# A change to a kernel

A Trainium2 kernel in raw Bass. Each change is traced through the code before it is run; then its result is given, and at the end why.

## The inputs

From the reference program:

~~~python
D_MODEL = 1024
BATCH = 1
SEQ = 256
DEPTH = 2
HEAD_DIM = 64
Q_BLOCK = 128
NSA_HEADS = 8
NSA_KV_HEADS = 2
CMP_LEN = 32
CMP_STRIDE = 16
CMP_HIDDEN = 256
SLC_LEN = 64
SLC_TOPN = 16
NSA_WINDOW = 512
FORCE_SCORE = 1e4
SB_HEADS = 4
SWA_HEADS = 4
SWA_KV_HEADS = 2
SWA_WINDOW = 128
NUM_BUCKETS = 32
MAX_DISTANCE = 128
N_BIAS_HEADS = NSA_HEADS + SWA_HEADS
D_FF = 2816
NORM_EPS = 1e-6
NEG_INF = -1e30
N_BRANCHES = 3
SPLIT_SIZES = (
    NSA_HEADS * HEAD_DIM,
    NSA_KV_HEADS * HEAD_DIM, NSA_KV_HEADS * HEAD_DIM,
    NSA_KV_HEADS * HEAD_DIM, NSA_KV_HEADS * HEAD_DIM,
    NSA_KV_HEADS * HEAD_DIM, NSA_KV_HEADS * HEAD_DIM,
    3 * NSA_HEADS,
    SB_HEADS * HEAD_DIM, SB_HEADS * HEAD_DIM, SB_HEADS * HEAD_DIM,
    SWA_HEADS * HEAD_DIM, SWA_KV_HEADS * HEAD_DIM, SWA_KV_HEADS * HEAD_DIM,
    N_BRANCHES * D_MODEL,
)
D_IN = sum(SPLIT_SIZES)
SPLIT_POINTS = tuple(int(p) for p in np.cumsum(SPLIT_SIZES)[:-1])
GRID_W = 64
CTX_LEN = 256
EPS = 1e-6
def setup_inputs(seed=0):
    out = dict(first_inputs(seed))
    for name, value in second_inputs(seed + 1).items():
        if name != "x":
            out[name + "_2"] = value
    return out
def setup_inputs(seed=0):
    import zlib
    import numpy as np
    out = dict(_drawn_inputs(seed))
    spreads = {}
    factors = {'ffn1_norm': 3.906,
     'mix_norm': 3.49,
     'nsa_q_norm': 8.0,
     'nsa_k_norm': 8.0,
     'swa_q_norm': 8.0,
     'swa_k_norm': 8.0,
     'swa_sinks': 62.592,
     'ffn2_norm': 4.733,
     'norm_mix_g_2': 4.305,
     'norm_mlp_g_2': 25.041,
     'hy_conv_b_2': 4.547,
     'attn_sink_2': 8.0,
     'final_g_2': 20.576,
     'ret_log_rate_2': 27.712,
     'od_w_in_2': 8.0,
     'od_w_out_2': 8.0}
    for name, (base, spread) in spreads.items():
        noise = np.random.default_rng([zlib.crc32(name.encode()), seed]).standard_normal(out[name].shape)
        drawn = base * np.exp(spread * noise) if base else spread * noise
        out[name] = jnp.asarray(drawn.astype(out[name].dtype))
    for name, factor in factors.items():
        out[name] = (out[name] * factor).astype(out[name].dtype)
    return out
~~~

## The kernel

This version passes the check below. Parts that the changes do not touch are left out, as marked.

~~~python
import concourse.bass as bass
from concourse import mybir
from contextlib import ExitStack
import numpy as np
F32 = mybir.dt.float32
F32R = mybir.dt.float32r
ALU = mybir.AluOpType
ACT = mybir.ActivationFunctionType
AX = mybir.AxisListType
NEG = -1e30
EPS = 1e-6
MARKS = []
DEBUG = None
DBG_NC = None
class Queue:
    def __init__(self, sem):
        self.sem, self.items, self.n, self.seen = sem, [], 0, {}
    def wait(self, *after):
        for token in after:
            if isinstance(token, list):
                self.wait(*token)
            elif token is not None and self.seen.get(token[0].name, 0) < token[1]:
                self.seen[token[0].name] = token[1]
                self.items.append((None, token))
    def put(self, instruction, *after):
        self.wait(*after)
        self.items.append((instruction, None))
    def op(self, instruction, *after):
        self.wait(*after)
# ... lines 30 to 32 left out
    def dma(self, instruction, sem, *after):
        self.wait(*after)
        self.items.append((instruction, (sem[0], 16)))
        sem[1] += 16
        return (sem[0], sem[1])
    def last(self):
        return (self.sem, self.n)
    def run(self, eng):
        for instruction, token in self.items:
            if instruction is None:
                eng.wait_ge(token[0], token[1])
            elif token is None:
                instruction(eng)
            else:
                instruction(eng).then_inc(token[0], token[1])
# ... lines 48 to 63 left out
    blk = np.kron(np.eye(2), np.full((64, 64), 1 / 64)).astype(np.float32)
# ... lines 65 to 115 left out
AHEAD = 3
LOW = AHEAD * (2048 + 4096) + 8192
HIGH = 53200 - LOW
def build(nc, t, out):
    ctx = ExitStack()
    with ctx:
# ... lines 122 to 126 left out
        mem = dict(f=plain, r=rounded,
                   banks=[ctx.enter_context(nc.psum_tensor(f"bank{i}", [128, 512], F32)) for i in range(8)],
                   flat=nc.dram_tensor("bias_rows", [12, 128 * 512], F32, kind="Internal"))
# ... lines 130 to 152 left out
def program(t, out, mem, sem, order):
    queues = {n: Queue(sem(f"s_{n}")) for n in ("pe", "act", "dve", "pool", "sp")}
    pe, act, dve, pool, sp = (queues[n] for n in ("pe", "act", "dve", "pool", "sp"))
    MARKS.clear()
    def dump(name, ap, n):
        if DEBUG is not None and order is not None:
# ... lines 159 to 163 left out
            tk = load(d, ap, [sem("dbg_" + name), 0], [q.last() for q in (pe, act, dve, pool)])
            for q in (pe, act, dve, pool, sp):
                q.wait(tk)
    def mark(name):
        MARKS.append((name, sum(1 for x in pe.items if x[0])))
        if DEBUG is not None and order is not None and not name.startswith("  "):
# ... lines 170 to 173 left out
            tk = load(d.rearrange("p (c n) -> p c n", c=8)[:, :, 0:w_], X[:, :, 0:w_], [sem("dbg_" + name), 0], [q.last() for q in (pe, act, dve, pool)])
            for q in (pe, act, dve, pool, sp):
                q.wait(tk)
    banks, flat = mem["banks"], mem["flat"]
# ... lines 178 to 185 left out
    RAW, SPLIT, HS = 0, AHEAD * 2048, AHEAD * (2048 + 4096)
    top, END = [LOW], LOW + HIGH
# ... lines 188 to 200 left out
    freed = [None] * 8
# ... lines 202 to 210 left out
    def load_raw(m):
# ... lines 212 to 214 left out
        for lo, hi, off, n, k, src in parts:
            dst = raw[lo:hi, off:off + n]
            if callable(k):
                dst = k(dst)
            elif k > 1:
                dst = dst.rearrange("p (k n) -> p k n", k=k)
            units[m] = sp.dma(lambda e, dst=dst, src=src: e.dma_start(dst, src), slot_sem[i], raw_free[i])
    def split_raw(m):
# ... lines 223 to 225 left out
        i, ready = m % AHEAD, units[m]
# ... lines 227 to 245 left out
    class Unit:
        def __init__(self, parts, width, kind="split"):
            held[0] = False
            bring_more()
            self.m, self.kind = taken[0], kind
            taken[0] += 1
            plan.append((parts, width, kind))
            self.i = self.m % AHEAD
            if order is not None:
                self.ready = units[self.m]
            else:
                self.ready = None
            self.width = width
            self.raw = words(RAW + 2048 * self.i, width)
# ... lines 260 to 272 left out
        for src, n in parts:
# ... lines 274 to 285 left out
    def fence():
        tokens = [q.last() for q in (pe, act, dve, pool)]
        for q in (pe, act, dve, pool):
            q.wait(tokens)
        return tokens
    def mms(steps, *after):
        pe.wait(*after)
        for s in steps[:-1]:
            pe.put(lambda e, s=s: e.matmul(s[0], s[1], s[2], start=s[3], stop=s[4]), *s[5:])
        s = steps[-1]
        return pe.op(lambda e: e.matmul(s[0], s[1], s[2], start=s[3], stop=s[4]), *s[5:])
# ... lines 297 to 305 left out
    def split_sums(tiles, *after):
        n = len(tiles[0][1])
        pe.wait(*after)
# ... lines 309 to 312 left out
    def transposes(steps, *after):
        pe.wait(*after)
# ... lines 315 to 318 left out
    def a_act(o, i, f, *after, bias=0.0, scale=1.0, accum=None):
        if accum is None:
            return act.op(lambda e: e.activation(o, i, f, bias=bias, scale=scale), *after)
        return act.op(lambda e: e.activation(o, i, f, bias=bias, scale=scale, accum_out=accum), *after)
    def a_copy(o, i, *after, scale=1.0):
        return act.op(lambda e: e.activation(o, i, ACT.Copy, scale=scale), *after)
    def tt(q, o, a, b, op, *after):
        return q.op(lambda e: e.tensor_tensor(o, a, b, op), *after)
    def ts(q, o, a, s1, s2, op0, op1, *after):
        if op1 is None:
            return q.op(lambda e: e.tensor_scalar(o, a, s1, None, op0), *after)
        return q.op(lambda e: e.tensor_scalar(o, a, s1, s2, op0, op1), *after)
    def stt(o, a, s, b, op0, op1, *after):
        return dve.op(lambda e: e.scalar_tensor_tensor(o, a, s, b, op0, op1), *after)
# ... lines 333 to 336 left out
    def load(dst, src, s, *after):
        return sp.dma(lambda e: e.dma_start(dst, src), s, *after)
    def split(hi_f, hi, lo, src, *after, q=None):
        k = a_copy(hi, src, *after)
        return [k, tt(q or dve, lo, src, hi_f, ALU.subtract, k, *after)]
    def rsqrt(r, m, tmp, *after):
        k = a_act(r, m, ACT.Sqrt, *after, bias=epsc)
        k = recip(r, r, k)
        k = tt(dve, tmp, r, r, ALU.mult, k, *after)
        k = stt(tmp, m, EPS, tmp, ALU.add, ALU.mult, k)
# ... lines 347 to 352 left out
    ones, ones1024, ones512 = take(128), take(128), take(128)
    cols = take(360)
    sinks, asinks, lrate = take(8), take(8), take(8)
    epsc, onec, spare, nsinks, nasinks = take(1), take(1), take(1), take(8), take(8)
# ... lines 357 to 360 left out
    X = grid(take(4096), c=8)
    rstd, sqs, sqt, ntmp = [None], [None], [None, None], [None, None]
    def scratch(n):
        rstd[0] = take(n)
# ... lines 365 to 367 left out
        return top[0]
    BASE = top[0]
    PHASE = scratch(256)
    HSf = seen(HS, 8192).rearrange("p (a c n) -> p a c n", a=2, c=8)
    HSr = split_words(HS, 8192).rearrange("p (a c n) -> p a c n", a=2, c=8)
    def hx(k, lo, hi):
        return HSr[:, 0, k, lo:hi], HSr[:, 1, k, lo:hi]
# ... lines 375 to 378 left out
    s_ph = [[sem(f"s_phase{i}"), 0] for i in range(2)]
    setup_at = top[0]
    top[0] = PHASE + 22 * 512 + 1024 + 512
    onehot = take(1024)
    relb = [take(128) for _ in range(4)]
    rrow = [take(512) for _ in range(4)]
    R = [take(128) for _ in range(3)]
    cc = grid(take(16), c=8)
    zero = take(160)
    CH = top[0]
# ... lines 389 to 396 stand in the diff
        return row(R[tile][at:at + n, :], src, s_vec[tile], act if tile == 0 else sp)
    c_tok = load(base, t["c_base"], s_c)
    xin = grid(take(2048), c=2)
    xsq = grid(take(2048), c=8)
    s_x1 = [sem("s_x1"), 0]
    x_tok = [load(xin[:, i:i + 1, :], t["x"][:, i * 128:i * 128 + 128, :].rearrange("b p d -> p b d"), s)
             for i, s in enumerate((s_x, s_x1))]
    sp.wait(x_tok)
    hold()
# ... lines 406 to 422 left out
    for name in ("nsa_q_norm", "swa_q_norm", "nsa_k_norm", "swa_k_norm", "hy_freq_2", "hy_b1_2", "hy_b2_2"):
        place[name] = 240 + at
        n = t[name].shape[0]
        for half in range(2):
            row(R[2][at:at + n, half * 64:half * 64 + 64], t[name], s_vec[2])
        at += n
    nrows = [120, 96, at]
    row(sinks, t["swa_sinks"].rearrange("l h -> (l h)").partition_broadcast(128), s_row)
    row(asinks, t["attn_sink_2"].rearrange("l h -> (l h)").partition_broadcast(128), s_row)
    row(lrate, t["ret_log_rate_2"].rearrange("l a h -> (l a h)").partition_broadcast(128), s_row)
    row(relx[0:32, :], t["rel_bias"], s_row)
    vec_tok = [(v[0], v[1]) for v in s_vec]
    row_tok = row(onehot[0:33, :], t["c_onehot"], s_row)
    k1 = pool.op(lambda e: e.memset(ones, 1.0))
    k2 = pool.op(lambda e: e.memset(ones1024, 1.0 / 1024))
    k3 = pool.op(lambda e: e.memset(ones512, 1.0 / 512))
    k4 = pool.op(lambda e: e.memset(epsc, EPS))
    k5 = pool.op(lambda e: e.memset(relx[32:33, :], 1.0), k4)
    pool.op(lambda e: e.memset(onec, 1.0), k5)
    def col(name, i=0, n=1):
        j = place[name] + i
        return cols[:, j:j + n]
# ... lines 445 to 448 left out
        freed[i] = k = d_copy(cols[:, r * 120:r * 120 + nrows[r]], b[:, 0:nrows[r]], k)
        return k
    def turn_in(src, o, toks, squares=None):
        for tile in range(2):
            for g in range(2):
                b, i, fr = bank()
                k = transposes([(b[:, j * 128:j * 128 + 128], src[:, tile, (4 * g + j) * 128:(4 * g + j + 1) * 128])
                                for j in range(4)], fr, toks[tile])
                part = (slice(4 * g, 4 * g + 4), slice(o + tile * 128, o + tile * 128 + 128))
                if squares is None:
                    freed[i] = (a_copy if g else d_copy)(X[:, part[0], part[1]], grid(b[:, :], c=4), k)
                else:
                    freed[i] = k = d_copy(X[:, part[0], part[1]], grid(b[:, :], c=4), k)
# ... lines 462 to 474 stand in the diff
        emitted[0] = 1
    def prepare():
        ka = a_act(lrate, lrate, ACT.Exp, row_tok)
        columns(1)
        k = columns(2)
        k = ts(dve, col("nsa_q_norm", 0, 4), col("nsa_q_norm", 0, 4), 0.125, None, ALU.mult, None, k)
        ts(dve, nsinks, sinks, -1.0, None, ALU.mult, None, row_tok)
        ts(dve, nasinks, asinks, -1.0, None, ALU.mult, None)
        ts(dve, lrate, lrate, -1.0, None, ALU.mult, None, ka)
        ka = a_act(cc[:, :, 0], col("c_2", 0, 8), ACT.Silu, k)
        ka = a_act(cc[:, :, 1], col("c_ctx_2", 0, 8), ACT.Silu)
# ... lines 486 to 489 left out
        ka = split(*ch, cc.rearrange("p k a -> p (k a)"), ka)
        chf, clf = (grid(seen(CH + 16 * a, 16), c=8) for a in range(2))
        a_copy(A4[:, :, 0:2], chf, ka, k)
# ... lines 493 to 496 left out
        pe.wait(k)
    flat_tok = [None] * 4
    def relative():
        rb_free = [None] * 4
        for h in range(12):
# ... lines 502 to 506 left out
            k = mms([(b[:, :], lhs[0:33, :], onehot[0:33, half:half + 512], True, True)], k, row_tok, fr)
            rb_free[h % 4] = k
            freed[i] = k = a_copy(rrow[h % 4], b[:, :], k, flat_tok[h % 4])
            dst = flat[h, :].rearrange("(p n) -> p n", n=512)
            flat_tok[h % 4] = act.dma(lambda e, dst=dst, h=h: e.dma_start(dst, rrow[h % 4]), s_flat[h % 4], k)
            if h % 4 == 3:
                yield
    def chain(*steps):
        for g in steps:
# ... lines 516 to 523 stand in the diff
            c = self.c
            s, acc = self.sq[c % 2], self.acc
            k = a_act(s, X[:, c, self.lo:self.hi], ACT.Square, token, self.free[c % 2])
            if c == 1:
                a_act(spare, epsc, ACT.Sqrt)
            if c == 0:
                self.free[0] = self.sum = pool.op(lambda e: e.tensor_copy(acc, s), k, sums_done[0])
            elif c < 7:
                self.free[c % 2] = self.sum = tt(pool, acc, acc, s, ALU.add, k, self.sum)
# ... lines 533 to 538 stand in the diff
            self.k = mms([(b, ones1024, self.sq[1], False, True)], self.k)
            return self.k
        def finish(self):
            return root(self.lo, self.hi, self.flush())
    def root(lo, hi, *after):
        r = rstd[0][:, lo:hi]
# ... lines 545 to 550 stand in the diff
        def finish(self):
            return root(0, 512, self.b.flush(), self.a.flush())
    class Context:
        def __init__(self):
            top[0] = PHASE + 22 * 512 + 1024
            self.cin = grid(take(2048), c=2)
            self.st = Stats(256, 512, ([take(256), take(256)], take(256)))
            f = [q.last() for q in (pe, act, dve, pool)]
            self.tok = load(self.cin, t["ctx_2"].rearrange("b (c p) d -> p (b c) d", p=128), s_x, f)
        def steps(self):
            for _ in range(3):
                yield
            yield from turn_in(self.cin, 256, [self.tok] * 2)
            k = [act.last(), dve.last()]
            for c in range(8):
# ... lines 566 to 573 stand in the diff
        if not isinstance(st, Known):
            fence()
        k = st.finish()
        r = rstd[0]
        n = st.hi - st.lo
        res = []
        tf = [None, None]
        for c in range(8):
            tmp = ntmp[c % 2][:, 0:n]
            hi_f, hi, lo = HSf[:, 0, c, 0:n], HSr[:, 0, c, 0:n], HSr[:, 1, c, 0:n]
            kk = []
            for s in range(n // 256):
                ss = slice(256 * s, 256 * s + 256)
                kk.append(stt(tmp[:, ss], X[:, c, ss], w(c, s), r[:, ss], ALU.mult, ALU.mult, k, tf[c % 2]))
            if shift is None:
                kk = split(hi_f, hi, lo, tmp, kk, q=pool if c % 2 else dve)
            else:
                ka = [a_act(hi[:, 256 * s:256 * s + 256], tmp[:, 256 * s:256 * s + 256], ACT.Identity, kk[s],
                            bias=shift(c, s)) for s in range(n // 256)]
                kk = ka + [stt(lo[:, 256 * s:256 * s + 256], tmp[:, 256 * s:256 * s + 256], shift(c, s),
                               hi_f[:, 256 * s:256 * s + 256], ALU.add, ALU.subtract, ka[s]) for s in range(n // 256)]
            tf[c % 2] = kk
# ... lines 596 to 608 stand in the diff
            g = unit(wg, 0, 8, blk * 256, 256)
            bs = [bank(), bank()]
            tiles = [(bs[j][0][:, 0:256], [(g.part(k, j * 128), hx(k, 0, 256), hk[k]) for k in range(8)])
                     for j in range(2)]
            if blk == 0:
                k = split_sums(tiles, bs[0][2], bs[1][2], g.ready)
# ... lines 615 to 621 stand in the diff
            for j in range(2):
                b, i, fr = bs[j]
# ... lines 624 to 636 stand in the diff
                u = unit(wd, k0, kn, blk * 256, 256)
                for j in range(2):
                    k = split_sum(bs[j][0][:, 0:256],
                                  [(u.part(kk, j * 128), (hr[:, k0 + kk, :], lr[:, k0 + kk, :]), hidk[k0 + kk])
                                   for kk in range(kn)], bs[j][2], u.ready, first=k0 == 0, last=k0 == 16)
                    if k0 == 16:
                        b, i, fr = bs[j]
                        o = blk * 2 + j
                        freed[i] = ko = stt(X[:, o, 0:256], b[:, 0:256], 0.5, X[:, o, 0:256], ALU.mult, ALU.add, k)
# ... lines 646 to 649 left out
                if filler is not None and not (blk == 3 and k0 == 16):
                    next(filler, None)
        if filler is not None:
            assert next(filler, None) is None
        return st
    def ada(l):
# ... lines 656 to 659 left out
        for blk in range(25):
            todo = rest
            if blk < 24:
# ... lines 663 to 668 left out
                k = accumulate(b[:, 0:256], pairs, fr, u.ready)
                ka = a_copy(tmp[blk % 2][0:4, :], b[0:4, 0:256], k, tf[blk % 2])
                u.free(k)
                rest = (blk, b, i, ka)
            if todo is not None:
# ... lines 674 to 679 left out
                bias = col("ada_b_2", l * 48 + 2 * n, 2).unsqueeze(2).to_broadcast([128, 2, 2])
# ... lines 681 to 683 left out
        stt(gm[:, 0:8, :], mods[:, 8:16, :], 1.0,
            col("norm_mix_g_2", l * 8, 8).unsqueeze(2).to_broadcast([128, 8, 2]), ALU.add, ALU.mult, k)
        stt(gm[:, 8:16, :], mods[:, 32:40, :], 1.0,
            col("norm_mlp_g_2", l * 8, 8).unsqueeze(2).to_broadcast([128, 8, 2]), ALU.add, ALU.mult, k)
    def softmax(v, nb, n, sb, st, k, bias, nsink=None, factor=None, ftok=None, bank_i=None, rq=None):
        nm, rs, es = st[:, 0, 0:nb], st[:, 1, 0:nb], st[:, 2, 0:nb]
        src = v
        if bias is not None:
            if rq is None:
                k = tt(dve, sb, v, bias, ALU.add, k, ftok)
            elif len(rq) == 1:
                k = stt(sb, v, rq[0], bias, ALU.mult, ALU.add, k, ftok)
            else:
                k = [stt(sb[:, j, :], v[:, j, :], rq[j], bias[:, j, :], ALU.mult, ALU.add, k, ftok) for j in range(nb)]
            freed[bank_i] = k
            src = sb
        k = dve.op(lambda e: e.tensor_reduce(nm, src, AX.X, ALU.max, negate=True), k)
        if nsink is not None:
            k = tt(dve, nm, nm, nsink, ALU.min, k)
        kx = k
        for j in range(nb):
            k = a_act(sb[:, j, :], src[:, j, :], ACT.Exp, kx, bias=nm[:, j:j + 1], accum=rs[:, j:j + 1])
# ... lines 706 to 717 left out
    def attend(jobs, fill):
# ... lines 719 to 723 left out
        def first(u, s):
# ... lines 725 to 728 left out
            dve.wait(pf[s])
            act.wait(pf[s])
# ... lines 731 to 758 left out
    def mixer(l, st):
        mark(f"mix{l}")
        top[0] = PHASE
# ... lines 762 to 779 left out
        SB = [[T[:, 768 * e + 384 * a:768 * e + 384 * a + 384] for a in range(2)] for e in range(2)]
# ... lines 781 to 786 left out
        hk = rms(st, lambda c, s: col("mix_norm", l * 8 + c))
# ... lines 788 to 794 left out
        def headnorm(dst, b, i, n, k, wcol, res):
# ... lines 796 to 798 left out
            ka = a_act(sq_, b[:, 0:n], ACT.Square, k, hnf[s])
# ... lines 800 to 808 left out
        def queries(dst, b, i, k, wcol, x, res):
# ... lines 810 to 812 left out
            ka = a_act(sq_, b[:, :], ACT.Square, k, hnf[s])
# ... lines 814 to 823 left out
        def project(u, js, fr, b, first=True):
# ... lines 825 to 841 left out
        def stick():
            sbf = [None] * 2
            for j in range(2):
                k, k1, k2, k3 = {}, {}, {}, {}
                bs = [bank(), bank()]
# ... lines 847 to 853 left out
                for e in range(2):
                    L = SB[e][0]
# ... lines 856 to 872 left out
                for e in range(2):
                    lo, L, h = 64 * e, SB[e][0], 2 * j + e
# ... lines 875 to 882 left out
        bs = [bank(), bank()]
# ... lines 884 to 887 left out
        for e, (dst, x) in enumerate(((sq, 0.125), (sk, 1.0))):
# ... lines 889 to 914 left out
        for kv in range(2):
# ... lines 916 to 920 left out
            for g in range(2):
                for par in range(2):
                    lo = par * 64
# ... lines 924 to 970 left out
        freed[i] = gk = a_act(gT, b[0:24, 0:256], ACT.Sigmoid, k, hnf[0])
# ... lines 972 to 975 left out
        freed[i] = hnf[0] = gk = d_copy(gates, grid(b[:, 0:48], c=2), k)
# ... lines 977 to 1011 left out
        freed[i] = vck = a_copy(vc[0:15, :, :], grid(b[0:15, 0:128], c=2), k)
# ... lines 1013 to 1081 left out
        for g in range(2):
            for i_ in range(2):
# ... lines 1084 to 1096 left out
                def close(b, k, g=g, i_=i_):
                    p = slice(g * 64, g * 64 + 64)
                    return keep(b, k, p, slice(6, 8), i_ * 128, 128, grid(b[p, 0:256], c=2))
                lo = 128 * (1 - i_)
                jobs.append(dict(scores=scores, values=vals, nb=2, n=n, after=[s2, wkk],
                                 bias=Tw[:, 2 * g:2 * g + 2, lo:lo + n], ftok=[t_tok, rqk],
# ... lines 1103 to 1106 left out
        top[0] = MARK
        lows[0] = pool
        act.wait(pe.last(), dve.last())
        dve.wait(act.last(), pe.last())
# ... lines 1111 to 1122 left out
        done_ = [q.last() for q in (pe, act, dve)]
        for q in (act, dve, pool):
            q.wait(done_)
        bg4 = bg.rearrange("p (r c) n -> p r c n", r=3)
        sgk = []
        for c in range(4):
            v = bg4[:, :, 2 * c:2 * c + 2, :].rearrange("p r c n -> p r (c n)")
            sgk.append(a_act(v, v, ACT.Sigmoid, bgk[0]))
        dump(f'yh{l}', Yf[:, 0], 2048); dump(f'yl{l}', Yf[:, 1], 2048); dump(f'bg{l}', bg, 6144)
        top[0] = PHASE
# ... lines 1133 to 1136 left out
        for blk in range(4):
            cs = slice(blk * 256, blk * 256 + 256)
# ... lines 1139 to 1145 left out
            for j in range(2):
# ... lines 1147 to 1149 left out
                def branch(dst, k0, kn, *after):
                    return split_sum(dst, [(u.part(k, j * 128), (Yr[:, 0, k, :], Yr[:, 1, k, :]))
                                           for k in range(k0, k0 + kn)], u.ready, *after)
                branch(b[:, 0:256], 0, 4, fr, done_)
                k = branch(b[:, 256:512], 4, 2)
                k2 = branch(b2[:, 0:256], 6, 2, fr2)
                if j == 1:
                    u.free(k2)
                tm = tmp[o % 2]
                k = tt(dve, tm[:, 0, :], b[:, 0:256], bg[:, o, :], ALU.mult, k, tmpf[o % 2], sgk[blk])
                freed[i] = ka = tt(dve, tm[:, 1, :], b[:, 256:512], bg[:, 8 + o, :], ALU.mult)
                freed[i2] = kb = tt(dve, tm[:, 2, :], b2[:, 0:256], bg[:, 16 + o, :], ALU.mult, k2)
                q = pool if o < 6 else dve
                k = tt(q, tm[:, 0, :], tm[:, 0, :], tm[:, 1, :], ALU.add, ka)
# ... lines 1164 to 1170 stand in the diff
            tiles = [(bs[j][0][:, 0:256], [(u.part(k, j * 128), (Mr[:, k, :], Ml[:, k, :]), mk[k]) for k in range(8)])
                     for j in range(2)]
            for j in range(2):
                o = blk * 2 + j
                b, i, fr = bs[j]
                if blk or j:
                    k = split_sum(*tiles[j], fr, u.ready) if blk else k
                else:
                    k = split_sums(tiles, fr, bs[1][2], u.ready)
                freed[i] = ko = tt(dve, X[:, o, 0:256], b[:, 0:256], X[:, o, 0:256], ALU.add, k)
# ... lines 1181 to 1185 left out
    def modnorm(st, l, which):
        return rms(st, lambda c, s: GM[l][:, 8 * which + c, s:s + 1],
                   lambda c, s: MODS[l][:, 24 * which + c, s:s + 1])
    def residual(b, k, o, l, which, seqs):
        for s in range(seqs):
            cs = slice(256 * s, 256 * s + 256)
            k2 = stt(X[:, o, cs], b[:, cs], MODS[l][:, 16 + 24 * which + o, s:s + 1], X[:, o, cs],
                     ALU.mult, ALU.add, k)
        return k2
    def mlp(l, st, seqs):
        mark(f"mlp{l}")
        top[0] = PHASE2
# ... lines 1198 to 1201 left out
        hk = modnorm(st, l, 1)
        rtf = [None, None]
        st = Stats(0, n)
        hfree = None
        for half in range(seqs):
            hidk = []
            for blk in range(part // 2):
                u = unit(t["mlp_w1_2"][l], 0, 8, (half * part + blk * 2) * 128, 256)
                bs = [bank(), bank()]
                tiles = [(bs[j][0][:, 0:n], [(u.part(k, j * 128), hx(k, 0, n), hk[k]) for k in range(8)])
                         for j in range(2)]
                if half + blk == 0:
                    k = split_sums(tiles, bs[0][2], bs[1][2], u.ready)
                for j in range(2):
                    c = blk * 2 + j
                    b, i, fr = bs[j]
                    if half + blk:
                        k = split_sum(*tiles[j], fr, u.ready)
                    r = rt[c % 2]
                    freed[i] = k2 = a_act(r, b[:, 0:n], ACT.Relu, k, rtf[c % 2])
# ... lines 1222 to 1225 left out
            for blk in range(4):
                bs = [bank(), bank()]
                for k0 in range(0, part, 8):
                    u = unit(t["mlp_w2_2"][l], half * part + k0, 8, blk * 256, 256)
                    for j in range(2):
                        b, i, fr = bs[j]
                        k = split_sum(b[:, 0:n], [(u.part(kk, j * 128), (hr[:, k0 + kk, :], lr[:, k0 + kk, :]), hidk[k0 + kk])
                                                  for kk in range(8)], fr, u.ready, first=k0 == 0, last=k0 == part - 8)
                        if k0 == part - 8:
                            freed[i] = ko = residual(b, k, blk * 2 + j, l, 1, seqs)
                            if half == seqs - 1:
                                st.add(ko)
                    if half == seqs - 1 and blk == 3 and k0 == part - 8:
                        hold()
                    u.free(k)
            hfree = k
        return st
    def even(st):
# ... lines 1244 to 1251 stand in the diff
        keep_at = top[0]
        CE = take(128 + 512 + 1024)
# ... lines 1254 to 1260 stand in the diff
        V = grid(take(512), c=4)
        cu_at = top[0]
        CU = [take(512) for _ in range(2)]
        cuf = [None] * 2
        x1 = grid(take(1024), c=2)
        CD = words(BASE, 2308)
        cm, sm, cmT, smT = (grid(CD[:, 512 * a:512 * a + 512], c=2) for a in range(4))
        zf, ex = CD[:, 2048:2304], CD[:, 2304:2308]
# ... lines 1269 to 1277 stand in the diff
            ka = a_copy(r, b[:, 0:256], k, cuf[j % 2], scale=sc)
            freed[i] = kc_ = a_copy(dst[:, 256:512], b[:, 256:512], k, scale=sc)
            def rest():
                b2, i2, fr2 = bank()
                k = mms([(b2[:, 0:256], pair, r, True, True)], ka, fr2, e_tok)
                freed[i2] = k = tt(dve, tb, b2[:, 0:256], sin2, ALU.mult, k, cuf[j % 2], e_tok)
                k1 = tt(dve, dst[:, 0:256], r, cos2, ALU.mult, ka)
                cuf[j % 2] = k = tt(dve, dst[:, 0:256], dst[:, 0:256], tb, ALU.add, k1, k)
# ... lines 1286 to 1289 left out
        for jj in range(2):
            u = paired(w, 1536, 4, 2 * jj, 2)
            bs = [bank(), bank()]
            tiles = [(bs[j][0][:, :], [(u.part(k, j * 128), hx(k, 0, 512), hk[k]) for k in range(8)]) for j in range(2)]
            if jj == 0:
                k = split_sums(tiles, bs[0][2], bs[1][2], u.ready)
            for j in range(2):
                b, i, fr = bs[j]
                if jj:
                    k = split_sum(*tiles[j], fr, u.ready)
                if rest is not None:
# ... lines 1301 to 1305 left out
        k = split_sum(b[:, :], [(u.part(k, 0), hx(k, 0, 512)) for k in range(8)], fr, u.ready)
# ... lines 1307 to 1321 left out
        def convolve():
            for part, blk in ((1, 0), (2, 0), (1, 1), (2, 1), (0, 0), (0, 1)):
                u = unit(w, 0, 8, part * 512 + blk * 256, 256)
                for jj in range(2):
# ... lines 1326 to 1328 left out
                    k = split_sum(b[:, :], [(u.part(k, jj * 128), hx(k, 0, 512)) for k in range(8)], fr, u.ready)
# ... lines 1330 to 1332 left out
                    freed[i] = ka = a_copy(cu, b[:, :], k, cuf[c % 2])
                    k = ts(dve, o, cu, col("conv_w", 12 + c), col("hy_conv_b_2", c), ALU.mult, ALU.add, ka, ck.get("x1", None))
                    o2, cu2 = o.rearrange("p (s n) -> p s n", s=2), cu.rearrange("p (s n) -> p s n", s=2)
                    k = stt(o2[:, :, 1:256], cu2[:, :, 0:255], col("conv_w", c), o2[:, :, 1:256], ALU.mult, ALU.add, k)
                    k = stt(o2[:, :, 0:255], cu2[:, :, 1:256], col("conv_w", 24 + c), o2[:, :, 0:255], ALU.mult, ALU.add, k)
# ... lines 1338 to 1345 left out
        def keep(k, c, q0, n, src):
# ... lines 1347 to 1410 left out
        def taps():
# ... lines 1412 to 1414 left out
            act.wait(f)
            dve.wait(f)
# ... lines 1417 to 1423 left out
            for tile in range(2):
                for d in range(2):
# ... lines 1426 to 1428 left out
                    ka = a_act(tw[d], dec[:, d, :], ACT.Exp, k0, tf[d], scale=ex[:, tile:tile + 1])
# ... lines 1430 to 1474 left out
        for q_ in (act, dve, pool):
            q_.wait(f)
        top[0] = keep_at
# ... lines 1478 to 1491 left out
        for s in range(2):
            for kc_ in range(2):
                Z = Zf[kc_]
                for a, m in enumerate((cm, sm)):
# ... lines 1496 to 1504 left out
                k3 = tt(dve, yim, Z[:, 1, :], hre, ALU.mult)
                k2 = tt(dve, tmpw, Z[:, 0, :], him, ALU.mult, k1)
                zff[kc_] = yk[s] = tt(dve, yim, yim, tmpw, ALU.subtract, k3, k2)
        for s in range(2):
            ss = slice(s * 256, s * 256 + 256)
            for j in range(4):
                b, i, fr = bank()
                js = slice(j * 128, j * 128 + 128)
                k = accumulate(b[:, 0:256], [(Yf[s][:, kc_, js], cmT[:, kc_, :]) for kc_ in range(2)]
                               + [(Yf[s][:, 2 + kc_, js], smT[:, kc_, :]) for kc_ in range(2)], fr, yk[s])
                freed[i] = k = stt(z[:, j, ss], z[:, j, ss], col("hy_bias_2", j), b[:, 0:256], ALU.mult, ALU.add, k, zk)
# ... lines 1516 to 1518 left out
        for q_ in (act, dve, pool):
            q_.wait(pe.last())
        wo = t["ev_w_out_2"][0]
        st = Stats(0, 512)
        for blk in range(4):
            cs = slice(blk * 256, blk * 256 + 256)
# ... lines 1525 to 1530 left out
            bs = [bank(), bank()]
            tiles = [(bs[j][0][:, :], [(u.part(4 + k, j * 128), (Yar[:, k, :], Yal[:, k, :]), kept) for k in range(4)]
                      + [(u.part(k, j * 128), (Yhr[:, k, :], Yhl[:, k, :]), yhk) for k in range(4)]) for j in range(2)]
            if blk == 0:
                k = split_sums(tiles, bs[0][2], bs[1][2], u.ready)
            for j in range(2):
                o = blk * 2 + j
                b, i, fr = bs[j]
                if blk:
                    k = split_sum(*tiles[j], fr, u.ready)
# ... lines 1541 to 1546 left out
    def odd(st):
        mark("odd")
        top[0] = PHASE2
        CO = take(2048 + 1024 + 256)
        cs_ = [(CO[:, 1024 * d:1024 * d + 512], CO[:, 1024 * d + 512:1024 * d + 1024]) for d in range(2)]
        dist = [CO[:, 2048 + 512 * d:2560 + 512 * d] for d in range(2)]
        mask = [CO[:, 3072 + 128 * d:3200 + 128 * d] for d in range(2)]
        Y = grid(take(4096), c=16)
        kr = grid(take(1024), c=2)
        qd = [grid(take(512), c=2) for _ in range(2)]
        kd = [grid(take(1024), c=2) for _ in range(2)]
        V = grid(take(2048), c=4)
        G = [grid(take(1024), c=4) for _ in range(2)]
        Ds = [take(512) for _ in range(2)]
        A = grid(take(1024), c=4)
# ... lines 1562 to 1573 stand in the diff
        rot, sc, pv, gated, dused = [pe.last(), dve.last(), pool.last()], [], [], [], [[], []]
        act.wait(pool.last())
        dve.wait(act.last(), pool.last())
        pool.wait(act.last(), dve.last())
        for h in range(4):
            act.wait(rot, pv, gated)
            dve.wait(sc)
            u = unit(w, 0, 8, 1024 + h * 256, 256)
            bs = [bank(), bank()]
            k = split_sums([(bs[c][0][:, :], [(u.part(k, c * 128), hx(k, 0, 512), hk[k]) for k in range(8)])
                            for c in range(2)], bs[0][2], bs[1][2], u.ready)
            for c in range(2):
                b, i, fr = bs[c]
                freed[i] = kb = a_copy(kr[:, c, :], b[:, :], k, scale=1.0 / 16)
# ... lines 1588 to 1590 left out
            for c in range(2):
                k = split_sum(b[:, c * 256:c * 256 + 256], [(u.part(k, c * 128), hx(k, 0, 256), hk[k]) for k in range(8)],
                              fr, u.ready)
            freed[i] = ka = a_copy(qr, grid(b[:, :], c=2), k)
            u.free(k)
            dks = []
            for d in range(2):
                dk = a_act(Ds[d], dist[d], ACT.Exp, o_tok, dused[d], scale=lrate[:, d * 4 + h:d * 4 + h + 1])
                diag = Ds[d][:, 384 * d:384 * d + 128]
                dks.append(tt(dve, diag, diag, mask[d], ALU.mult, dk))
            rk = []
            for d in range(2):
                co, si = cs_[d]
                for src, dst, n, kk in ((qr, qd[d], 256, ka), (kr, kd[d], 512, kb)):
                    k1 = tt(dve, dst[:, 0, :], src[:, 0, :], co[:, 0:n], ALU.mult, kk, o_tok)
                    k2 = tt(dve, tr[:, 0:n], src[:, 1, :], si[:, 0:n], ALU.mult, dve.last())
                    k1 = tt(dve, dst[:, 0, :], dst[:, 0, :], tr[:, 0:n], ALU.subtract, k1, k2)
                    k2 = tt(dve, dst[:, 1, :], src[:, 1, :], co[:, 0:n], ALU.mult)
                    k1 = tt(dve, tr[:, 0:n], src[:, 0, :], si[:, 0:n], ALU.mult, k1)
                    k1 = tt(dve, dst[:, 1, :], dst[:, 1, :], tr[:, 0:n], ALU.add, k1, k2)
                rk.append(k1)
            rot, sc = rk, []
            vk = []
            for half in range(2):
                u = unit(w, 0, 8, 2048 + h * 512 + half * 256, 256)
                for t2 in range(2):
                    b, i, fr = bank()
                    for tile in range(2):
                        tok = (2 * t2 + tile) * 128
                        k = split_sum(b[:, tile * 256:tile * 256 + 256],
                                      [(hx(k, tok, tok + 128), u.part(k, 0, 256)) for k in range(8)], fr, u.ready)
# ... lines 1622 to 1625 left out
            def gate_units():
                for d in range(2):
                    for half in range(2):
                        u = unit(w, 0, 8, 4096 + d * 2048 + h * 512 + half * 256, 256)
                        b, i, fr = bank()
                        for e_ in range(2):
                            k = split_sum(b[:, e_ * 256:e_ * 256 + 256],
                                          [(u.part(k, e_ * 128), hx(k, 0, 256)) for k in range(8)], fr, u.ready)
                        freed[i] = kk = a_act(G[d][:, 2 * half:2 * half + 2, :], grid(b[:, :], c=2), ACT.Silu, k)
# ... lines 1635 to 1638 left out
            for d in range(2):
# ... lines 1640 to 1665 left out
                if h == 3 and d == 1:
                    next(gu, None)
                    yk = [split(Yf[:, c:c + 4, :], Yr[:, c:c + 4, :], Yl[:, c:c + 4, :], Y[:, c:c + 4, :], gated, pe.last(), q=pool)
                          for c in (0, 4, 8)]
                ob = []
                for c2 in range(2):
                    b, i, fr = bank()
                    for e_ in range(2):
                        c = c2 * 2 + e_
                        o = b[:, e_ * 256:e_ * 256 + 256]
                        cs = slice(c * 128, c * 128 + 128)
                        full = [jt for jt in range(4) if jt != half_tile]
                        st_ = [(o, V[:, jt, cs], A[:, jt, :], x == 0, False) for x, jt in enumerate(full)]
                        st_.append((o[:, only], V[:, half_tile, cs], A[:, half_tile, only], False, True))
                        pv = k = mms(st_, fr, ak, vk)
                    k2 = a_act(sqb[:, c2 * 2:c2 * 2 + 2, :], grid(b[:, :], c=2), ACT.Square, k, gated)
# ... lines 1682 to 1686 left out
                k = mms([(b[:, 0:256], ones512, sqb[:, 0, :], True, True)], fr, k2)
                freed[i] = kr_ = a_act(rs, b[:, 0:256], ACT.Sqrt, k, dve.last(), bias=epsc)
                kr_ = recip(rs, rs, kr_)
                def tail(d=d, h=h, ob=ob, kr_=kr_, k=k, last=gated):
                    for c2 in range(2):
# ... lines 1692 to 1700 left out
                        else:
                            kp = tt(q, o, o, g, ALU.mult, k2, sk[d])
                            kp = tt(q, yv, yv, o, ALU.add, kp, last)
# ... lines 1704 to 1711 left out
        for q in (act, pool):
            q.wait(dve.last(), pool.last())
        st = Stats(0, 256)
        for blk in range(4):
            bs = [bank(), bank()]
            for k0 in range(0, 16, 8):
                u = unit(t["od_w_out_2"][0], k0, 8, blk * 256, 256)
                for j in range(2):
                    b, i, fr = bs[j]
                    k = split_sum(b[:, 0:256], [(u.part(kk, j * 128), (Yr[:, k0 + kk, :], Yl[:, k0 + kk, :]), yk[k0 + kk])
                                                for kk in range(8)], fr, u.ready, first=k0 == 0, last=k0 == 8)
                    if k0 == 8:
                        freed[i] = ko = residual(b, k, blk * 2 + j, 1, 0, 1)
                        st.add(ko)
                if blk == 3 and k0 == 8:
                    hold()
                u.free(k)
# ... lines 1729 to 1735 stand in the diff
            q.wait(flat_tok)
        st = mixer(l, st)
        context = Context() if l == 1 else None
        st = ffn(l, "ffn2", st, context.steps() if l == 1 else None)
    st = even(Pair(st, context.st))
    st = mlp(0, st, 2)
    st = odd(st)
    st = mlp(1, st, 1)
    mark("final")
    fence()
    k = st.finish()
    top[0] = PHASE2
    O = grid(take(2048), c=2)
    F = grid(take(2048), c=8)
    fk = [stt(F[:, c, :], X[:, c, 0:256], col("final_g_2", c), rstd[0][:, 0:256], ALU.mult, ALU.mult, k) for c in range(8)]
    s_out = [sem("s_out"), 0]
    for tile in range(2):
# ... lines 1753 to 1759 left out
        o_tok = load(out[0, tile * 128:tile * 128 + 128, :], O[:, tile, :], s_out, ks)
    sp.wait(o_tok)
# ... lines 1762 to 1779 left out
~~~

## The check

Each version is built for the chip and then run in the instruction-level simulator with its race detector on. The run must end, and the outputs must be finite and agree with the reference within bounds. A version can fail by a data race, a semaphore race, a deadlock, NaN or inf, wrong values, a read of memory that it has not written, or a refusal by the build. The simulator fills memory that was never written with NaN and refuses most reads of bytes that still belong to an earlier tile.

## Change 1, to the kernel above

~~~diff
--- before.py
+++ after.py
@@ -389,8 +389,8 @@
     ch = take_split(16)
     top[0] = setup_at
     place = {}
-    def row(dst, src, s, q=sp):
-        return q.dma(lambda e: e.dma_start(dst, src), s)
+    def row(dst, src, s, q=sp, *after):
+        return q.dma(lambda e: e.dma_start(dst, src), s, *after)
     s_vec = [[sem(f"s_vec{i}"), 0] for i in range(3)]
     def vec(tile, at, name, src, n):
         place[name] = tile * 120 + at
@@ -462,13 +462,11 @@
                     k = a_act(squares[:, part[0], tile * 128:tile * 128 + 128], X[:, part[0], part[1]], ACT.Square, k)
                 yield k
     pe.wait(c_tok)
-    first = []
-    for n, k in enumerate(turn_in(xin, 0, x_tok, xsq)):
-        first.append(k)
-        if n % 2:
-            tile = slice(n // 2 * 128, n // 2 * 128 + 128)
-            first = [mms([(banks[7][:, tile], ones1024, xsq[:, c, tile], c == 0, c == 7) for c in range(8)], k3, first)]
-    a_act(spare, epsc, ACT.Sqrt, k4)
+    squared = list(turn_in(xin, 0, x_tok, xsq))
+    for i in range(2):
+        tile = slice(128 * i, 128 * i + 128)
+        first = mms([(banks[7][:, tile], ones1024, xsq[:, c, tile], c == 0, c == 7) for c in range(8)],
+                    k3, squared[2 * i:2 * i + 2])
     columns(0)
     if order is not None:
         split_raw(0)
@@ -516,8 +514,8 @@
             yield from g
     sums_done = [None]
     class Stats:
-        def __init__(self, lo, hi, scratch_=None):
-            self.lo, self.hi, self.c = lo, hi, 0
+        def __init__(self, lo, hi, scratch_=None, also=None):
+            self.lo, self.hi, self.c, self.also = lo, hi, 0, also
             self.sq, self.acc = scratch_ or ([v[:, 0:hi - lo] for v in sqt], sqs[0][:, 0:hi - lo])
             self.free, self.sum = [None, sums_done[0]], None
         def add(self, token):
@@ -533,6 +531,8 @@
             else:
                 self.k = k
             self.c += 1
+            if self.also is not None:
+                self.also.add(token)
         def flush(self):
             b = banks[7][:, self.lo:self.hi]
             mms([(b, ones1024, self.acc, True, False)], self.sum, freed[7])
@@ -545,6 +545,22 @@
         freed[7] = k = a_act(r, banks[7][:, lo:hi], ACT.Sqrt, *after, bias=epsc)
         sums_done[0] = k = recip(r, r, k)
         return k
+    class Weighted:
+        def __init__(self, w):
+            self.w, self.hi, self.ready = w, None, []
+        def add(self, token):
+            c = len(self.ready) if self.hi is None else len(self.ready) + 1
+            k = a_act(HSr[:, 0, c, 0:256], X[:, c, 0:256], ACT.Copy, token, scale=self.w(c))
+            self.low()
+            self.hi = k
+            if c == 7:
+                self.low()
+        def low(self):
+            if self.hi is not None:
+                c = len(self.ready)
+                self.ready.append([self.hi, stt(HSr[:, 1, c, 0:256], X[:, c, 0:256], self.w(c), HSf[:, 0, c, 0:256],
+                                                ALU.mult, ALU.subtract, self.hi)])
+                self.hi = None
     class Pair:
         def __init__(self, a, b):
             self.a, self.b, self.lo, self.hi = a, b, 0, 512
@@ -566,8 +582,8 @@
                 self.st.add(k)
                 yield
     class Known:
-        def __init__(self, lo, hi, k):
-            self.lo, self.hi, self.k = lo, hi, k
+        def __init__(self, lo, hi, k, also):
+            self.lo, self.hi, self.k, self.also = lo, hi, k, also
         def finish(self):
             return root(self.lo, self.hi, self.k)
     def rms(st, w, shift=None):
@@ -596,13 +612,18 @@
             res.append(kk)
         sums_done[0] = tf
         return res
+    def weighted(name, l):
+        return Weighted(lambda c: col(f"{name}_norm", l * 8 + c))
     def ffn(l, name, st, filler=None):
         mark(f"{name}{l}")
+        f = [q.last() for q in (pe, act, dve, pool)]
         wg, wu, wd = (t[f"{name}_w_{n}"][l] for n in ("gate", "up", "down"))
         top[0] = PHASE
         hf, hr, lr = (grid(a, c=22) for a in take_split(22 * 256))
         sg = grid(take(4 * 256), c=4)
-        hk = rms(st, lambda c, s: col(f"{name}_norm", l * 8 + c))
+        hk = st.also.ready
+        for q in (act, dve, pool):
+            q.wait(f)
         sgf = [None] * 4
         hidk = [None] * 22
         for blk in range(11):
@@ -615,7 +636,13 @@
             else:
                 for j in range(2):
                     k = split_sum(*tiles[j], bs[j][2], g.ready)
+            if blk == 0:
+                r, rk = rstd[0][:, 0:256], st.finish()
             g.free(k)
+            gk = []
+            for j in range(2):
+                s = (blk * 2 + j) % 4
+                gk.append(tt(dve, sg[:, s, :], bs[j][0][:, 0:256], r, ALU.mult, k, rk, sgf[s]))
             if filler is not None:
                 next(filler, None)
             u = unit(wu, 0, 8, blk * 256, 256)
@@ -624,13 +651,14 @@
                 c = blk * 2 + j
                 k = split_sum(b[:, 256:512], [(u.part(k, j * 128), hx(k, 0, 256)) for k in range(8)], u.ready)
                 s = c % 4
-                ka = a_act(sg[:, s, :], b[:, 0:256], ACT.Silu, k, sgf[s])
-                freed[i] = kd = tt(dve, sg[:, s, :], sg[:, s, :], b[:, 256:512], ALU.mult, ka)
+                ka = a_act(sg[:, s, :], sg[:, s, :], ACT.Silu, gk[j])
+                ka = tt(pool, sg[:, s, :], sg[:, s, :], r, ALU.mult, ka, rk)
+                freed[i] = kd = tt(dve, sg[:, s, :], sg[:, s, :], b[:, 256:512], ALU.mult, ka, k)
                 sgf[s] = hidk[c] = split(hf[:, c, :], hr[:, c, :], lr[:, c, :], sg[:, s, :], kd)
             u.free(k)
             if filler is not None:
                 next(filler, None)
-        st = Stats(0, 256)
+        st = Stats(0, 256, also=weighted("ffn1", 1) if name == "ffn2" and l == 0 else None)
         for blk in range(4):
             bs = [bank(), bank()]
             for k0, kn in ((0, 8), (8, 8), (16, 6)):
@@ -1164,7 +1192,7 @@
                 k = tt(q, tm[:, 0, :], tm[:, 0, :], tm[:, 2, :], ALU.add, k, kb)
                 tmpf[o % 2] = k = split(Mf[:, o, :], Mr[:, o, :], Ml[:, o, :], tm[:, 0, :], k)
                 mk.append(k)
-        st = Stats(0, 256)
+        st = Stats(0, 256, also=weighted("ffn2", l))
         for blk in range(4):
             u = unit(t["w_out"][l], 0, 8, blk * 256, 256)
             bs = [bank(), bank()]
@@ -1244,8 +1272,6 @@
         mark("even")
         top[0] = BASE
         assert scratch(512) == PHASE2
-        hk = modnorm(st, 0, 0)
-        top[0] = PHASE2
         x0 = grid(take(2048), c=4)
         z = grid(take(2048), c=4)
         Yaf, Yar, Yal = (grid(a, c=4) for a in take_split(2048))
@@ -1254,7 +1280,8 @@
         pair, cos2, sin2 = CE[:, 0:128], CE[:, 128:384], CE[:, 384:640]
         wmask = grid(CE[:, 640:1664], c=2)
         f = [q.last() for q in (pe, act, dve, pool)]
-        e_tok = load(CE, t["c_even"], s_ph[0], f)
+        e_tok = row(CE, t["c_even"], s_ph[0], act, f)
+        hk = modnorm(st, 0, 0)
         w = t["ev_w_in_2"][0]
         q = grid(take(2048), c=4)
         kk_ = take(512)
@@ -1269,9 +1296,9 @@
         w1, w2 = take(64), take(64)
         hd = [take(256), take(256)]
         f = [q.last() for q in (pe, act, dve, pool)]
-        load(CD, t["c_dft"], s_ph[1], f)
-        load(w1[0:33, :], t["hy_w1_2"][0], s_ph[1], f)
-        d_tok = load(w2[0:64, :], t["hy_w2_2"][0], s_ph[1], f)
+        row(CD, t["c_dft"], s_ph[1], act, f)
+        row(w1[0:33, :], t["hy_w1_2"][0], s_ph[1], act)
+        d_tok = row(w2[0:64, :], t["hy_w2_2"][0], s_ph[1], act)
         mark("  proj")
         def rope(j, b, i, k, dst, sc):
             r, tb = CU[j % 2][:, 0:256], CU[j % 2][:, 256:512]
@@ -1562,12 +1589,12 @@
         Yf = grid(seen(HS, 4096), c=16)
         Yr, Yl = grid(split_words(HS, 4096), c=16), grid(split_words(HS + 4096, 4096), c=16)
         f = [q.last() for q in (pe, act, dve, pool)]
+        o_tok = row(CO, t["c_odd"], s_ph[0], act, f)
         hk = modnorm(st, 1, 0)
         qr = grid(ntmp[0], c=2)
         tr = ntmp[1]
         sqb = grid(words(SQT2, 1024), c=4)
         rs = rstd[0][:, 0:256]
-        o_tok = load(CO, t["c_odd"], s_ph[0], f)
         w = t["od_w_in_2"][0]
         mark("  ret")
         window = [[0, None, 256, 128], [384, 256, 128, 0]]
@@ -1729,7 +1756,10 @@
         return st
     SQT2 = BASE + 512
     PHASE2 = BASE + 5 * 512
-    st = Known(0, 256, first)
+    also = weighted("ffn1", 0)
+    for c in range(8):
+        also.add(dve.last())
+    st = Known(0, 256, first, also)
     for l in range(2):
         st = ffn(l, "ffn1", st, chain(prepare(), ada(l)) if l == 0 else ada(l))
         for q in (pe, act, dve, pool):
~~~

### Trace

1. The diff, hunk by hunk.
 - `row` gains `*after`.
 - Setup: the statistics matmuls into `banks[7]` follow all of `turn_in`, and `a_act(spare, epsc, ACT.Sqrt, k4)` goes.
 - `Stats` gains `also`, and `add` forwards its token.
 - New `Weighted`: ACT writes `HSr[:, 0, c, 0:256]`, DVE writes `HSr[:, 1, c, 0:256]`, both from X times a column.
 - `Known` carries `also`.
 - `ffn`: the `rms` call goes, `hk = st.also.ready`, and act, dve and pool wait on `f`.
 - `ffn` block loop: `st.finish()` moves into block 0. New `gk` reads columns 0:256 of each gate bank into `sg`, and Silu and a pool multiply work in `sg`.
 - The `Stats` of `ffn2` (layer 0) and of `mixer` get a `Weighted`.
 - `even` and `odd`: constant loads move to the ACT queue, and `modnorm` comes after the load.
 - Start: eight `also.add(dve.last())`.

2. Arithmetic. Before, gate and up both took x·w·r. Now they take x·w, and r is constant along the contraction. `gk` gives g·r, then come Silu, `ALU.mult` by r and `ALU.mult` by the raw up bank, so silu(g·r)·r·u. This equals the old silu(g·r)·(u·r). The values agree.

3. Who fills HS before the gate reads it? For `Known`, `add` runs with c = 0 to 7. At c = 0 `ready` is empty and `hi` is None, so index 0. At c = 1 `hi` is set, so the index is 0 + 1; `low()` then appends entry 0. At c = 7 the second `low()` appends entry 7. Eight entries, each `[act token, dve token]`, go into `tiles` as `hk[k]`. `dve.last()` is taken after `turn_in`, whose X copies with `squares` are all `d_copy`, and after `columns(0)`, whose `cols` copy is also DVE. RAW on X, `cols` and HS is closed by those tokens.

4. Operand legality. `ACT.Copy` with `scale=self.w(c)` is a [128,1] operand. The Trainium skill's page "ScalarE activation tables: per-element evaluation and per-set limits" allows scale as an immediate or a per-partition pointer, while noting Copy gets its own operand handling. `ACT.Exp` here already takes a column scale. The pool multiply reads `sg` and `r`, both SBUF, so GpSimd touches no PSUM. No fault shows.

5. The removed wait on `k4`. Does `root` read `epsc` before its memset? `first` waits only on `k3`, which precedes `k4` on pool. In `ffn`, however, `f = [q.last() for q in (pe, act, dve, pool)]` includes a pool token at or past `k4`, and `q.wait(f)` on act precedes `st.finish()`. The filler begins later still. Closed.

6. HS overwritten too early? In `ffn2` of layer 0, `st.add(ko)` at block 0 comes after a down matmul that stands on PE behind every gate and up matmul; the page "TensorE: Matmul & The Clock Gate" states matmuls complete in program order. HS readers are done. In `mixer`, `Weighted` writes HS while `Mr`, `Ml` are still read by blocks 1 to 3. Where `Mf` lies is in lines 1133 to 1136, which are left out, so no finding is drawn.

7. `rstd` and `sums_done`. `r` is read through all 11 blocks. The next write is the next `root`, after `flush`, which depends on sums whose tokens descend from the last hidden tile. The following `rms` fences; a following `ffn` waits on `f`. Closed.

8. Constant loads. `e_tok = row(CE, ..., act, f)` makes ACT wait on all four compute queues before issuing, and readers wait on `e_tok`. The three loads on `s_ph[1]` rise by 48 and `d_tok` is the final total, so no partial count is used. `o_tok` has the same form and its readers name it. Closed.

9. The gate banks. In each block, `tiles` uses `bs[j][0][:, 0:256]`, and the up sums use `b[:, 256:512]` of the same `bs[j]`. A bank is [128, 512] float32, 2 KiB per partition, so both halves are one bank and all four quadrants.
 - Old order: Silu on `b[:, 0:256]` waited on `k` of the up sum in that bank, so nothing read while PE wrote it.
 - New order: `gk.append(tt(dve, sg[:, s, :], bs[j][0][:, 0:256], r, ALU.mult, k, rk, sgf[s]))` waits on the gate's `k`.
 - The up sum is `split_sum(b[:, 256:512], [...], u.ready)`. Its only token is `u.ready`; `gk[j]` and `fr` are absent.
 So does anything keep PE off the bank during the DVE read?

10. Candidates for that order. `freed[i]` is set at `kd` and is consulted only when the bank is next taken. `gk[j]` is waited on by Silu on ACT only. `u.ready` is the weight split. It could order PE after `gk` only if a DVE part of that split were queued behind `gk`. The body of `bring_more` is left out, but the setup splits unit 0 before its `Unit` is created, which points to splitting ahead; then the split of `u` is queued earlier than `gk`. The filler can put other PE work between, but it carries no wait on `gk`, and `ffn2` of layer 0 has no filler.

11. Hand run. Block 0: gate sums fill banks A and B, and `k` is the last gate matmul. `st.finish()` puts Sqrt on ACT and a reciprocal on DVE, so `gk[0]` starts only after `rk`. Meanwhile PE may reach the up sum for j = 0 as soon as `u.ready` holds, and writes A columns 256:512 while DVE reads A columns 0:256. Block 5: `rk` is long met; DVE starts on A at the last gate matmul, the moment PE may start the up sum on A. The same holds for B at j = 1 if DVE lags. Block 10 has the same form.

12. Is disjointness of columns enough? The page "PSUM — Partial Sum Buffer" says a TensorE write and a VectorE read of one bank and quadrant at once raise `PSUM_COLLISION` even at disjoint columns, and asks for guarding by bank. So the bytes do not overlap, but the bank access is unordered.

13. Other ends. The in-place `sg` chain runs `gk`, Silu, pool, `kd`, `split`, each with the previous token, and reuse four tiles later waits on `sgf[s]`. No cycle is seen: PE waits on weight splits, DVE waits on earlier PE work.

14. Weighing. The arithmetic, tokens and loads hold. The place of `Mf` and the depth of splitting ahead stay unseen. The fault met first is the DVE read `gk` of a gate bank against the up matmuls into the same bank, from block 0 of the first `ffn`. The forecast is a PSUM bank conflict reported as a race; a pass remains possible if the unseen split order holds PE back.

Verdict before the run: it fails with a data race (chance of passing: 27 in 100).

### Result

The version failed with a data race.

~~~text
PsumBankConflict: PSUM bank conflict (core 0): DVE READ(bank5) and the earlier PE WRITE(bank5) both use PSUM bank 5, partitions 0-31, and nothing orders them: the earlier instruction is PE instruction #107 and engine DVE is only synchronized with PE instructions through #81.
Prior Instruction I-1438 :  PE Matmult out=[dt.float32@bank5_set+256:[[512, 128], [1, 256]]] in=[dt.float32r@rounded0_49_set+22016:[[26624, 128], [1, 256]], dt.float32r@rounded0_49_set+14080:[[26624, 128], [1, 128]]] start_tensor_calc=False stop_tensor_calc=True tile_size=(128, 128) tile_position=(0, 0)  update:S[s_pe]++1
Current Instruction I-23870 : DVE TensorTensor wait:S[s_dve]>=20 out=[dt.float32@plain1_set+18784:[[26576, 128], [1, 256]]] in=[dt.float32@bank5_set:[[512, 128], [1, 256]], dt.float32@plain1_set+6240:[[26576, 128], [1, 256]]] op=AluOpType.mult  update:S[s_dve]++1
~~~

## Trying a fix

Steps 9 to 12 found this. The DVE multiply reading `bank5_set`, columns 0:256, is a `gk`; PE #107, writing `bank5_set+256`, ends an up sum that never waited for it. DVE's synchronization through #81 covers only earlier PE work. The up sum must wait on `gk[j]`.

~~~diff
--- before.py
+++ after.py
@@ -650,5 +650,5 @@
                 b, i, fr = bs[j]
                 c = blk * 2 + j
-                k = split_sum(b[:, 256:512], [(u.part(k, j * 128), hx(k, 0, 256)) for k in range(8)], u.ready)
+                k = split_sum(b[:, 256:512], [(u.part(k, j * 128), hx(k, 0, 256)) for k in range(8)], u.ready, gk[j])
                 s = c % 4
                 ka = a_act(sg[:, s, :], sg[:, s, :], ACT.Silu, gk[j])
~~~

PE now starts each up sum after DVE has read the gate half of that same bank, in all 11 blocks; `kd` already waits on the up sum's `k`. No cycle appears: `gk` needs the gate sums and `rk`, whose statistics matmul is queued on PE ahead of the up sum. No count or space changes. A later fault hidden by the first, perhaps around `Weighted` in `mixer` or the moved loads, is the main risk. Chance of passing: 77 in 100.

The patched version passed the check.

The pass confirms that one missing wait was the whole fault the check met; the patched version was not run on a chip. The patch cures it by ordering each up sum after the DVE read of its bank. It gives up the overlap of that read with the same bank's up sum. The `gk` multiply could instead follow the up sum and wait on its `k`. The other hunks passed together; none was tested alone.

## Why change 1 failed

The deciding rule, from the message and the Trainium skill's PSUM page, is that two engines on one bank and quadrant need an order even at disjoint columns. Before the change the Silu, the gate half's only reader, came after the up sum's `k`. A run on a chip could go wrong too: the page says that access at the same time raises `PSUM_COLLISION` and that colliding reads mostly get wrong data.

The trace in hindsight. The forecast was right, and steps 9 to 12 decided it.

Step 5 is false in "`first` waits only on `k3`": the code passes `k3, squared[2 * i:2 * i + 2]`. Its conclusion on `k4` stands, through `f`.

Step 10 rested partly on left-out lines: "it carries no wait on `gk`" about the filler cannot be read off, since `prepare` ends in `pe.wait(k)` with the lines before it omitted, and the depth of splitting ahead was a guess. The message settles that neither orders the reported pair.

Step 8's "its readers name it" is too wide: the multiply by `mask[d]` names only `dk`, which itself waits on `o_tok`, so the conclusion stands.

Step 6 left the place of `Mf` open; the hunk it concerns is unchanged in the patched version, so the simulator accepts it.

To carry over. When one engine's access to a PSUM bank is moved past another engine's access to the same bank, and the two share a 32-partition quadrant, check that one of them still waits for the other, directly or through other tokens. Disjoint columns do not separate the two engines.
